# A change to a kernel

A Trainium2 kernel in Tile. Each change is traced through the code before it is run; then its result is given, and at the end why.

## The inputs

From the reference program:

~~~python
D_MODEL = 1024
BATCH = 1
SEQ = 1024
DEPTH = 1
GRID_W = 64
N_HEADS = 8
HEAD_DIM = 64
ATTN_W = N_HEADS * HEAD_DIM
NA_WIN_H = 8
NA_WIN_W = 16
SSM_W = 512
SSM_GROUP = 16
SSM_GROUPS = SSM_W // SSM_GROUP
SSM_STATE = 64
N_DIR = 2
DT_MIN = 1e-3
DT_MAX = 1e-1
LAMBDA_RE_MAX = -1e-4
N_BRANCH = 2
IN_COLS = 3 * ATTN_W + SSM_W + N_BRANCH * D_MODEL
D_FF = 2816
PLE_DIM = 256
RMS_EPS = 1e-6
kernel_name = "hybrid_natten_s5_macaron_block"
~~~

The reference program's inputs, by name, type and shape:

~~~text
x: float32 [1, 1024, 1024]
p: float32 [1, 1, 1024, 256]
ffn1_norm: float32 [1, 1024]
ffn1_w_gate: float32 [1, 1024, 2816]
ffn1_w_up: float32 [1, 1024, 2816]
ffn1_w_down: float32 [1, 2816, 1024]
mix_norm: float32 [1, 1024]
w_in: float32 [1, 1024, 4096]
na_rpb: float32 [1, 8, 15, 31]
ssm_lam_re: float32 [1, 2, 32, 64]
ssm_lam_im: float32 [1, 2, 32, 64]
ssm_log_dt: float32 [1, 2, 32]
ssm_b_re: float32 [1, 2, 32, 64, 16]
ssm_b_im: float32 [1, 2, 32, 64, 16]
ssm_c_re: float32 [1, 2, 32, 16, 64]
ssm_c_im: float32 [1, 2, 32, 16, 64]
ssm_d: float32 [1, 512]
ssm_glu_w: float32 [1, 512, 512]
ssm_glu_b: float32 [1, 512]
w_attn_out: float32 [1, 512, 1024]
w_ssm_out: float32 [1, 512, 1024]
w_out: float32 [1, 1024, 1024]
ffn2_norm: float32 [1, 1024]
ffn2_w_gate: float32 [1, 1024, 2816]
ffn2_w_up: float32 [1, 1024, 2816]
ffn2_w_down: float32 [1, 2816, 1024]
ple_norm: float32 [1, 1024]
ple_w_gate: float32 [1, 1024, 1024]
ple_w_proj: float32 [1, 256, 1024]
final_norm: float32 [1024]
~~~

## The kernel

This version passes the check below.

~~~python
import math
from contextlib import ExitStack, nullcontext
import concourse.bass as bass
import concourse.tile as tile
from concourse import mybir
from concourse._compat import with_exitstack
F32 = mybir.dt.float32
F32R = mybir.dt.float32r
I32 = mybir.dt.int32
AF = mybir.ActivationFunctionType
ALU = mybir.AluOpType
PSUM = bass.MemoryType.PSUM
DRAM = bass.MemoryType.DRAM
P = 128
SEQ = 1024
HT = 512
NF = 22
NK = 8
NH = 8
GRID = 64
L = 8
NCH = SEQ // L
NPAIR = 16
NPD = 32
XP = 2 * (NCH + 1)
XR = NPAIR * XP
KC0 = (0, 8, 24, 40)
KNC = (24, 32, 32, 24)
KVAR = (0, 1, 1, 2)
KF0 = (8, 0, 0, 0)
NEG = -1.0e30
PRI = 300
@with_exitstack
def encoder_block(ctx, tc, I, out):
    nc = tc.nc
    V, A, G, T = nc.vector, nc.scalar, nc.gpsimd, nc.tensor
    sb = ctx.enter_context(tc.tile_pool(name="sb", bufs=1))
    ps = ctx.enter_context(tc.tile_pool(name="ps", bufs=8, space=PSUM))
    dr = ctx.enter_context(tc.tile_pool(name="dr", bufs=1, space=DRAM))
    def const(name, shape, dt=F32):
        return sb.tile(shape, dt, name=name)
    def tl(tag, bufs, shape, dt=F32, name=None):
        return sb.tile(shape, dt, tag=tag, bufs=bufs, name=name or tag)
    BUFS = dict(x=32, st=3, w=12, hid=12, tmp=4)
    def tx(name):
        return tl("x", BUFS["x"], [P, HT], F32R, name)
    def tst(name="st"):
        return tl("st", BUFS["st"], [P, 1024], F32, name)
    def tw(name, shape=(P, 1024), dt=F32R):
        return tl("w", BUFS["w"], list(shape), dt, name)
    def thid(name, shape=(P, HT), dt=F32R):
        return tl("hid", BUFS["hid"], list(shape), dt, name)
    def tmp(name, shape=(P, HT), dt=F32):
        return tl("tmp", BUFS["tmp"], list(shape), dt, name)
    late = {"pool": None}
    def tmq(name, shape=(P, HT)):
        if late["pool"] is None:
            return tmp(name, shape)
        return late["pool"].tile(list(shape), F32, tag="tmq", bufs=8, name=name)
    def bank(name):
        return ps.tile([P, HT], F32, tag="ps", name=name)
    def dtile(name, shape):
        return dr.tile(list(shape), F32, name=name)
    gains = const("gains", [P, 5, NK])
    nc.sync.dma_start(gains, I["gains"])
    ones = const("ones", [P, P])
    V.memset(ones, 1.0 / SEQ)
    eps = const("eps", [P, 1])
    V.memset(eps, 1.0e-6)
    ident = const("ident", [P, P])
    glub = const("glub", [P, 4])
    h_d = dtile("h_d", [P, NK * SEQ])
    u_d = dtile("u_d", [NPD, P, NCH])
    v_d = dtile("v_d", [SEQ, 512])
    o_d = dtile("o_d", [512, SEQ])
    g_d = dtile("g_d", [16, P, SEQ])
    y_d = dtile("y_d", [NPD, P, NCH])
    y2_d = dtile("y2_d", [512, SEQ])
    f_d = dtile("f_d", [NPAIR, P, 512])
    e_d = dtile("e_d", [NPD, P, 384])
    side = {"gen": None, "wait": 0}
    def start(gen):
        side["gen"], side["wait"] = gen, next(gen, None)
        if side["wait"] is None:
            side["gen"] = None
    def tick():
        if side["gen"] is None:
            return
        side["wait"] -= 1
        if side["wait"] <= 0:
            gen, side["gen"] = side["gen"], None
            w = next(gen, None)
            if w is not None:
                side["gen"], side["wait"] = gen, w
    def drain():
        gen, side["gen"] = side["gen"], None
        if gen is not None:
            for _ in gen:
                pass
    def split(hi, lo, src, eng=V):
        A.copy(hi, src)
        return eng.tensor_tensor(lo, src, hi.bitcast(F32), ALU.subtract)
    def loadw(src, eng=V):
        st = tst("wst")
        nc.sync.dma_start(st, src)
        hi, lo = tw("wh"), tw("wl")
        split(hi, lo, st, eng)
        return hi, lo
    def mm3(o, w, wsl, x, first, last):
        (wh, wl), (xh, xl) = w, x
        T.matmul(o, lhsT=wh[:, wsl], rhs=xh, start=first, stop=False)
        T.matmul(o, lhsT=wh[:, wsl], rhs=xl, start=False, stop=False)
        T.matmul(o, lhsT=wl[:, wsl], rhs=xh, start=False, stop=last)
    def ksl(k):
        return slice(k * P, (k + 1) * P)
    def hsl(t):
        return slice(t * HT, (t + 1) * HT)
    whole = {}
    def new_h():
        hb = tl("h", 1, [P, 2 * XR], F32, "hbuf")
        whole["h"] = hb[:, 0:2 * NK * HT].rearrange("p (j t c) -> p j t c", t=2, c=HT)
        return [[hb[:, (2 * j + t) * HT:(2 * j + t + 1) * HT] for t in range(2)] for j in range(NK)]
    mark = {}
    def behind():
        return tc.issue_after(mark["ins"]) if "ins" in mark else nullcontext()
    class Norm:
        def __init__(self, h, t):
            self.h, self.t, self.acc, self.rest, self.n = h, t, None, None, HT
        def add(self, j, eng=G, last=False):
            if last:
                self.rest = tmq("sq", [P, self.n])
                A.activation(self.rest, self.h[j][self.t], AF.Square)
            elif self.acc is None:
                self.acc = thid("acc", [P, self.n], F32)
                A.activation(self.acc, self.h[j][self.t], AF.Square)
            else:
                sq = tmq("sq", [P, self.n])
                A.activation(sq, self.h[j][self.t], AF.Square)
                eng.tensor_tensor(self.acc, self.acc, sq, ALU.add)
        def stat(self, r=None):
            m = bank("ms")[:, 0:self.n]
            T.matmul(m, lhsT=ones, rhs=self.acc, start=True, stop=self.rest is None)
            if self.rest is not None:
                T.matmul(m, lhsT=ones, rhs=self.rest, start=False, stop=True)
            q = tmq("rq", [P, self.n])
            r = thid("rs", [P, self.n], F32) if r is None else r
            A.activation(r, m, AF.Abs_reciprocal_sqrt, bias=eps)
            V.tensor_tensor(q, r, r, ALU.mult)
            V.scalar_tensor_tensor(q, m, eps, q, ALU.add, ALU.mult)
            V.tensor_scalar(q, q, -0.5, 1.5, ALU.mult, ALU.add)
            V.tensor_tensor(r, r, q, ALU.mult)
            self.r = r
        def apply(self, gi, res, every, pool=()):
            for j in range(NK):
                xn = tmq("xn")
                with behind():
                    V.scalar_tensor_tensor(xn, self.h[j][self.t], gains[:, gi, j:j + 1], self.r, ALU.mult, ALU.mult)
                hi, lo = tx("xh"), tx("xl")
                split(hi, lo, xn, G if j in pool else V)
                res.append((hi, lo))
                yield every
    def down(h, t, ws, hid, scale, post=None, leads=(1,) * NK):
        n = len(ws)
        m0 = 0
        for lead in leads:
            os_ = [bank("dn") for _ in range(lead)]
            for i in range(n):
                for m, o in enumerate(os_, m0):
                    mm3(o, ws[i], ksl(m), hid[i, t], i == 0, i == n - 1)
                    tick()
            with tc.high_priority(offset=PRI):
                for m, o in enumerate(os_, m0):
                    V.scalar_tensor_tensor(h[m][t], o, scale, h[m][t], ALU.mult, ALU.add)
            if post is not None:
                for m in range(m0, m0 + lead):
                    post(m)
            m0 += lead
    def down_norm(h, scale, gi, store=None):
        xn = [[], []]
        na, nb = Norm(h, 0), Norm(h, 1)
        def post_a(m):
            na.add(m)
            if store is not None:
                store(m, 0)
        def post_b(m):
            nb.add(m, V if m % 2 else G)
            if store is not None:
                store(m, 1)
        def first():
            yield 11
            na.stat()
            yield 2
            yield from na.apply(gi, xn[0], 2, range(8))
        def second(wait):
            yield wait
            nb.stat()
            yield 1
            yield from nb.apply(gi, xn[1], 1, (1, 3, 5, 7))
        def half(t, ws, hid):
            if t == 0:
                down(h, 0, ws, hid, scale, post_a, (6, 2))
                start(first())
            else:
                down(h, 1, ws, hid, scale, post_b, (6, 2))
                drain()
        return xn, half, second
    def after(n, fn):
        def gen():
            yield n
            fn()
        return gen()
    def chain(*gens):
        for g in gens:
            yield from g
    def ffn(h, xn, wg, wu, wd, first_side, rest_side, last, W0=None, r=None):
        pend = None
        for f0 in range(0, NF, 2):
            hid, W, ws = {}, [], []
            for i in range(2):
                W.append(W0 if f0 + i == 0 and W0 is not None else (loadw(wg[f0 + i]), loadw(wu[f0 + i])))
            if f0 == 0:
                start(first_side)
            for i in range(2):
                ws.append(loadw(wd[f0 + i]))
            for t in range(2):
                for i in range(2):
                    a, b = bank("ga"), bank("up")
                    ab = ((a, W[i][0]), (b, W[i][1]))
                    order = [(o, w, k) for o, w in ab for k in range(NK)]
                    if f0 + t + i == 0:
                        order.sort(key=lambda v: v[2])
                    for o, w, k in order:
                        mm3(o, w, ksl(k), xn[t][k], k == 0, k == NK - 1)
                        tick()
                    with tc.high_priority(offset=PRI):
                        s, pr = tmp("silu"), tmp("prod")
                        if r is None:
                            A.activation(s, a, AF.Silu)
                            V.tensor_tensor(pr, s, b, ALU.mult)
                        else:
                            V.tensor_tensor(s, a, r[t], ALU.mult)
                            V.tensor_tensor(pr, b, r[t], ALU.mult)
                            A.activation(s, s, AF.Silu)
                            V.tensor_tensor(pr, s, pr, ALU.mult)
                        hid[i, t] = (thid("ph"), thid("pl"))
                        mark["ins"] = split(*hid[i, t], pr).ins
                    if pend is not None:
                        down(h, 0, *pend, 0.5)
                        down(h, 1, *pend, 0.5)
                        pend = None
                if f0 == NF - 2:
                    if t == 0:
                        drain()
                    last(t, ws, hid)
            pend = (ws, hid)
            if f0 == 0:
                drain()
                if rest_side is not None:
                    start(rest_side)
    gen = {}
    vecs = []
    def c32(name):
        if not vecs:
            big = thid("pvec", [P, 16, NPD], F32)
            vecs.extend(big[:, i] for i in range(16))
        return vecs.pop()
    def gconst(name, shape):
        return gp.tile(list(shape), F32, name="g_" + name)
    def exp_parts(x, nm):
        k, r, q = c32(nm + "k"), c32(nm + "r"), c32(nm + "q")
        ki = c32(nm + "i").bitcast(I32)
        V.tensor_scalar(x, x, -87.3, 88.0, ALU.max, ALU.min)
        V.tensor_scalar(k, x, 1.4426950408889634, None, ALU.mult)
        V.tensor_scalar(k, k, 12582912.0, None, ALU.add)
        V.tensor_scalar(k, k, -12582912.0, None, ALU.add)
        V.scalar_tensor_tensor(r, k, -0.693359375, x, ALU.mult, ALU.add)
        V.scalar_tensor_tensor(r, k, 2.12194440054690583e-4, r, ALU.mult, ALU.add)
        V.tensor_scalar(q, r, 1.0 / 40320.0, None, ALU.mult)
        for n in range(7, 0, -1):
            V.scalar_tensor_tensor(q, q, 1.0 / math.factorial(n), r, ALU.add, ALU.mult)
        V.tensor_scalar(k, k, 127.0, None, ALU.add)
        V.tensor_copy(ki, k)
        V.tensor_scalar(ki, ki, 23, None, ALU.logical_shift_left)
        return ki.bitcast(F32), q
    def gen_params():
        prm = gconst("prm", [P, 3, NPD])
        nc.sync.dma_start(prm, I["ssm_p"])
        nc.sync.dma_start(ident, I["ident"])
        nc.sync.dma_start(glub, I["glub"])
        lr, li, ld = prm[:, 0], prm[:, 1], prm[:, 2]
        s, q = exp_parts(ld, "d")
        dt = c32("dt")
        V.tensor_tensor(dt, s, q, ALU.mult)
        V.tensor_tensor(dt, dt, s, ALU.add)
        V.tensor_scalar(lr, lr, -1.0e-4, None, ALU.min)
        xr, y = c32("xr"), c32("y")
        V.tensor_tensor(xr, lr, dt, ALU.mult)
        V.tensor_tensor(y, li, dt, ALU.mult)
        s, q = exp_parts(xr, "e")
        e, em1 = c32("e"), c32("em1")
        V.tensor_tensor(q, s, q, ALU.mult)
        V.tensor_tensor(e, q, s, ALU.add)
        V.tensor_scalar(em1, s, -1.0, None, ALU.add)
        V.tensor_tensor(em1, em1, q, ALU.add)
        k = c32("kk")
        V.tensor_scalar(k, y, 1.0 / (2.0 * math.pi), None, ALU.mult)
        V.tensor_scalar(k, k, 12582912.0, None, ALU.add)
        V.tensor_scalar(k, k, -12582912.0, None, ALU.add)
        for c in (-6.28125, -0.0019350051879882812, -3.0199159819e-7):
            V.scalar_tensor_tensor(y, k, c, y, ALU.mult, ALU.add)
        V.tensor_scalar(y, y, -3.1415925, 3.1415925, ALU.max, ALU.min)
        hpi = gconst("hpi", [P, 1])
        V.memset(hpi, math.pi / 2.0)
        s2, c2 = c32("s2"), c32("c2")
        A.activation(s2, y, AF.Sin, scale=0.5)
        A.activation(c2, y, AF.Sin, scale=0.5, bias=hpi)
        cm1, cs, sn = c32("cm1"), c32("cs"), c32("sn")
        V.scalar_tensor_tensor(cm1, s2, -2.0, s2, ALU.mult, ALU.mult)
        V.scalar_tensor_tensor(sn, s2, 2.0, c2, ALU.mult, ALU.mult)
        V.tensor_scalar(cs, cm1, 1.0, None, ALU.add)
        pw = tst("pw")[:, 0:(L + 1) * 2 * NPD].rearrange("p (n r g) -> p n r g", r=2, g=NPD)
        V.memset(pw[:, 0, 0], 1.0)
        V.memset(pw[:, 0, 1], 0.0)
        V.tensor_tensor(pw[:, 1, 0], e, cs, ALU.mult)
        V.tensor_tensor(pw[:, 1, 1], e, sn, ALU.mult)
        nr, den = c32("nr"), c32("den")
        V.tensor_tensor(nr, em1, cs, ALU.mult)
        V.tensor_tensor(nr, nr, cm1, ALU.add)
        ni = pw[:, 1, 1]
        t0, t1 = c32("t0"), c32("t1")
        V.tensor_tensor(den, lr, lr, ALU.mult)
        V.tensor_tensor(t0, li, li, ALU.mult)
        V.tensor_tensor(den, den, t0, ALU.add)
        V.reciprocal(den, den)
        fr, fi = gconst("fr", [P, NPD]), gconst("fi", [P, NPD])
        V.tensor_tensor(fr, nr, lr, ALU.mult)
        V.tensor_tensor(t0, ni, li, ALU.mult)
        V.tensor_tensor(fr, fr, t0, ALU.add)
        V.tensor_tensor(fr, fr, den, ALU.mult)
        V.tensor_tensor(fi, ni, lr, ALU.mult)
        V.tensor_tensor(t1, nr, li, ALU.mult)
        V.tensor_tensor(fi, fi, t1, ALU.subtract)
        V.tensor_tensor(fi, fi, den, ALU.mult)
        tq = thid("tq", [P, 4, NPD], F32)
        n = 1
        while n < L:
            a0, a1 = pw[:, 1:n + 1, 0], pw[:, 1:n + 1, 1]
            b0 = pw[:, n:n + 1, 0].broadcast_to([P, n, NPD])
            b1 = pw[:, n:n + 1, 1].broadcast_to([P, n, NPD])
            d0, d1 = pw[:, n + 1:2 * n + 1, 0], pw[:, n + 1:2 * n + 1, 1]
            tt = tq[:, 0:n]
            V.tensor_tensor(d0, a0, b0, ALU.mult)
            V.tensor_tensor(tt, a1, b1, ALU.mult)
            V.tensor_tensor(d0, d0, tt, ALU.subtract)
            V.tensor_tensor(d1, a0, b1, ALU.mult)
            V.tensor_tensor(tt, a1, b0, ALU.mult)
            V.tensor_tensor(d1, d1, tt, ALU.add)
            n *= 2
        pg = gconst("pg", [P, 2, NPD, L])
        pe = gconst("pe", [P, 2, NPD, L + 1])
        for ri in range(2):
            for d in range(2):
                src = pw[:, :, ri, d::2].rearrange("p n g -> p g n")
                for n in range(L + 1):
                    r = n if d == 0 else L - n
                    G.tensor_copy(pe[:, ri, d::2, r:r + 1], src[:, :, n:n + 1])
                    if n < L:
                        s_ = L - 1 - n if d == 0 else n
                        G.tensor_copy(pg[:, ri, d::2, s_:s_ + 1], src[:, :, n:n + 1])
        rho = const("rho", [P, 2, NPD])
        V.tensor_copy(rho[:, 0], pw[:, L, 0])
        V.tensor_copy(rho[:, 1], pw[:, L, 1])
        rhoi = const("rhoi", [P, 2, NPD])
        V.tensor_copy(rhoi[:, 0], pw[:, L, 1])
        V.tensor_scalar(rhoi[:, 1], pw[:, L, 1], -1.0, None, ALU.mult)
        gen.update(fr=fr, fi=fi, pg=pg, pe=pe, rho=rho, rhoi=rhoi)
        dk = gconst("dk", [32, NPAIR])
        dm = gconst("dm", [32, 16])
        nc.sync.dma_start(dk, I["ssm_d"])
        nc.sync.dma_start(dm, I["dmask"])
        gen.update(dk=dk, dm=dm)
    def gen_pair(pr):
        pd = slice(2 * pr, 2 * pr + 2)
        bc = gp.tile([P, 4, 2, 16], F32, tag="bc", bufs=1, name="bc")
        nc.sync.dma_start(bc, I["ssm_bc"][pr])
        bb = gp.tile([P, 2, 2, 16], F32, tag="bb", bufs=1, name="bb")
        t16 = gp.tile([P, 2, 16], F32, tag="t16", bufs=1, name="t16")
        fr = gen["fr"][:, pd].unsqueeze(2).broadcast_to([P, 2, 16])
        fi = gen["fi"][:, pd].unsqueeze(2).broadcast_to([P, 2, 16])
        def cmul(o0, o1, a0, a1, b0, b1, t, neg=False):
            G.tensor_tensor(o0, a0, b0, ALU.mult)
            G.tensor_tensor(t, a1, b1, ALU.mult)
            G.tensor_tensor(o0, o0, t, ALU.subtract)
            G.tensor_tensor(o1, a0, b1, ALU.mult)
            G.tensor_tensor(t, a1, b0, ALU.mult)
            if neg:
                G.tensor_tensor(o1, o1, t, ALU.add)
                G.tensor_scalar(o1, o1, -1.0, None, ALU.mult)
            else:
                G.tensor_tensor(o1, o1, t, ALU.add)
        cmul(bb[:, 0], bb[:, 1], fr, fi, bc[:, 0], bc[:, 1], t16)
        gm = gp.tile([P, 2, 2, L, 16], F32, tag="gm", bufs=1, name="gm")
        tg = gp.tile([P, 2, L + 1, 16], F32, tag="tg", bufs=1, name="tg")
        def pb(k, ri, n):
            return gen[k][:, ri, pd].unsqueeze(3).broadcast_to([P, 2, n, 16])
        def ib(ap, n):
            return ap.unsqueeze(2).broadcast_to([P, 2, n, 16])
        cmul(gm[:, 0], gm[:, 1], pb("pg", 0, L), pb("pg", 1, L), ib(bb[:, 0], L), ib(bb[:, 1], L), tg[:, :, 0:L])
        em = gp.tile([P, 2, 2, L + 1, 16], F32, tag="em", bufs=1, name="em")
        cmul(em[:, 0], em[:, 1], pb("pe", 0, L + 1), pb("pe", 1, L + 1), ib(bc[:, 2], L + 1), ib(bc[:, 3], L + 1), tg, neg=True)
        for g in range(2):
            for r in range(2):
                for d in range(2):
                    n0 = 1 - d
                    nc.sync.dma_start(e_d[2 * pr + g, r * 64:(r + 1) * 64, (1 + d) * P:(2 + d) * P],
                                      em[g * 64:(g + 1) * 64, r, d, n0:n0 + L].rearrange("p n o -> p (n o)"))
        bd = gp.tile([P, 2, 2, 32], F32, tag="bd", bufs=1, name="bd")
        G.memset(bd, 0.0)
        G.tensor_copy(bd[0:64, :, :, 0:16], bb[0:64])
        G.tensor_copy(bd[64:128, :, :, 16:32], bb[64:128])
        return lambda: gen_pair_products(pr, gm, em, bd)
    def gen_pair_products(pr, gm, em, bd):
        tp = bank("tp")
        for d in range(2):
            for ri in range(2):
                T.transpose(tp[:, (2 * d + ri) * P:(2 * d + ri + 1) * P],
                            gm[:, ri, d].rearrange("p s i -> p (s i)"), ident)
        fm = tst("fm")[:, 0:512]
        for d in range(2):
            A.copy(fm[:, d * 256:(d + 1) * 256].rearrange("p (g r q) -> p g r q", g=2, r=2),
                   tp[:, d * 256:(d + 1) * 256].rearrange("p (r g q) -> p g r q", g=2, r=2))
        nc.scalar.dma_start(f_d[pr], fm)
        kp = bank("kp")
        for d, (o, lag) in enumerate(((128, 0), (0, 1))):
            for ri in range(2):
                T.matmul(kp[0:32, o:o + P], lhsT=bd[:, ri, d],
                         rhs=em[:, ri, d, lag:lag + L].rearrange("p n o -> p (n o)"),
                         start=(ri == 0), stop=(ri == 1))
        ka = gp.tile([32, 240], F32, tag="ka", bufs=1, name="ka")
        V.tensor_copy(ka[:, 0:128], kp[0:32, 0:128])
        V.tensor_copy(ka[:, 128:240], kp[0:32, 144:256])
        V.tensor_tensor(ka[:, 112:128], ka[:, 112:128], kp[0:32, 128:144], ALU.add)
        V.scalar_tensor_tensor(ka[:, 112:128], gen["dm"], gen["dk"][:, pr:pr + 1], ka[:, 112:128], ALU.mult, ALU.add)
        for s in range(L):
            nc.sync.dma_start(e_d[2 * pr:2 * pr + 2, s * 16:(s + 1) * 16, 0:P],
                              ka[:, (L - 1 - s) * 16:(L - 1 - s) * 16 + P])
    gp_cm = tc.tile_pool(name="gp", bufs=1)
    gp = gp_cm.__enter__()
    h = new_h()
    rr = [gp.tile([P, HT], F32, name=f"rr{t}") for t in range(2)]
    n0 = [Norm(h, 0), Norm(h, 1)]
    xg = [[], []]
    def scaled(t, j):
        hi, lo = tx("xh"), tx("xl")
        A.activation(hi, h[j][t], AF.Copy, scale=gains[:, 0, j:j + 1])
        V.scalar_tensor_tensor(lo, h[j][t], gains[:, 0, j:j + 1], hi.bitcast(F32), ALU.mult, ALU.subtract)
        xg[t].append((hi, lo))
        n0[t].add(j)
    W0 = [loadw(I["wg1"][0])]
    for j in range(NK):
        nc.sync.dma_start(h[j][0], I["xT"][ksl(j), hsl(0)])
        scaled(0, j)
        if j == 0:
            W0.append(loadw(I["wu1"][0]))
    for j in range(NK):
        nc.sync.dma_start(h[j][1], I["xT"][ksl(j), hsl(1)])
    def early():
        yield 14
        n0[0].stat(rr[0])
        for j in range(NK):
            scaled(1, j)
        yield 26
        n0[1].stat(rr[1])
    def gen_all():
        gen_params()
        yield 30
        for pr in range(NPAIR):
            fin = gen_pair(pr)
            yield 30
            fin()
            yield 26
    def store_h(m, t):
        nc.scalar.dma_start(h_d[:, (2 * m + t) * HT:(2 * m + t + 1) * HT], h[m][t])
    u, last, u_second = down_norm(h, 0.5, 1, store_h)
    ffn(h, xg, I["wg1"], I["wu1"], I["wd1"], early(), gen_all(), last, W0, rr)
    gp_cm.__exit__(None, None, None)
    win = I["win"]
    ap_cm = tc.tile_pool(name="ap", bufs=1)
    ap_ = ap_cm.__enter__()
    def proj(w, t, name):
        o = bank(name)
        for k in range(NK):
            mm3(o, w, ksl(k), u[t][k], k == 0, k == NK - 1)
            tick()
        return o
    X = tl("h", 1, [P, 2 * XR], F32, "X")
    Xt = X[:, 0:1]
    xten, xoff, xps = Xt.tensor, Xt.offset, Xt.ap[0]
    def xap(off, dims):
        return bass.AP(tensor=xten, offset=xoff + off, ap=[list(xps)] + [list(d) for d in dims])
    Xv = X.rearrange("p (r g n) -> p r g n", r=2, g=NPAIR)
    def load_u(pr):
        ut = thid("ut", [P, 2, NCH], F32)
        nc.sync.dma_start(ut, u_d[2 * pr:2 * pr + 2].rearrange("g p c -> p g c"))
        return ut
    def inject_load(pr):
        fm = thid("fmi", [P, HT], F32)
        nc.sync.dma_start(fm, f_d[pr])
        return load_u(pr), fm
    def inject(pr, ut, fm):
        o = bank("inj")
        for g in range(2):
            for d in range(2):
                T.matmul(o[:, (2 * g + d) * NCH:(2 * g + d + 1) * NCH], lhsT=fm[:, (2 * d + g) * P:(2 * d + g + 1) * P],
                         rhs=ut[:, g], start=True, stop=True)
        for g in range(2):
            for r in range(2):
                dst = Xv[g * 64:(g + 1) * 64, r, pr, 1:1 + 2 * NCH]
                src = o[r * 64:(r + 1) * 64, g * 256:(g + 1) * 256]
                if g == r:
                    A.copy(dst, src)
                else:
                    V.tensor_copy(dst, src)
    def coef(k):
        return gen[k].rearrange("p r (g d) -> p r g d", d=2)
    rr0 = coef("rho")[:, 0:1].broadcast_to([P, 2, NPAIR, 2])
    rri = coef("rhoi")
    sc1 = const("sc1", [P, 2, NPAIR, 2])
    sc2 = const("sc2", [P, 2, NPAIR, 2])
    scan = {"c": 0}
    def scan_steps(n):
        for c in range(scan["c"], min(scan["c"] + n, NCH)):
            def at(off, r=None):
                dims = [[XP, NPAIR], [257 - 2 * off, 2]]
                if r is None:
                    return xap(off, [[XR, 2]] + dims)
                return xap(off + r * XR, dims)
            V.tensor_tensor(sc1, at(c), rr0, ALU.mult)
            V.tensor_tensor(sc2, at(c), rri, ALU.mult)
            V.tensor_tensor(sc1, sc1, at(c + 1), ALU.add)
            V.tensor_tensor(at(c + 1, 0), sc1[:, 0], sc2[:, 1], ALU.add)
            V.tensor_tensor(at(c + 1, 1), sc1[:, 1], sc2[:, 0], ALU.add)
            scan["c"] = c + 1
    def ssm_out(pr):
        ms = []
        for g in range(2):
            em = thid("emi", [P, 4, NCH], F32)
            nc.sync.dma_start(em[:, 0:3].rearrange("p a b -> p (a b)"), e_d[2 * pr + g])
            nc.sync.dma_start(em[:, 3], u_d[2 * pr + g])
            ms.append(em)
        xs = tw("xs", [P, 2, 2, NCH], F32)
        for g in range(2):
            for r in range(2):
                for d in range(2):
                    sd = Xv[g * 64:(g + 1) * 64, r, pr, d * (NCH + 2):d * (NCH + 2) + NCH]
                    (A.copy if g == r else V.tensor_copy)(xs[r * 64:(r + 1) * 64, g, d], sd)
        def go():
            o = bank("yo")
            for g in range(2):
                oo = o[:, g * NCH:(g + 1) * NCH]
                T.matmul(oo, lhsT=ms[g][:, 0], rhs=ms[g][:, 3], start=True, stop=False)
                for d in range(2):
                    T.matmul(oo, lhsT=ms[g][:, 1 + d], rhs=xs[:, g, d], start=False, stop=(d == 1))
            ys = tmp("ys", [P, 2, NCH])
            A.copy(ys, o[:, 0:2 * NCH].rearrange("p (g c) -> p g c", g=2))
            nc.scalar.dma_start(y_d[2 * pr:2 * pr + 2].rearrange("g p c -> p g c"), ys)
        return go
    rowm = const("rowm", [P, 2, 12])
    colm = const("colm", [P, 3, 32])
    nc.sync.dma_start(rowm, I["rowm"])
    nc.sync.dma_start(colm, I["colm"])
    vdr = v_d.rearrange("(r c) d -> r c d", c=GRID)
    qkv = {}
    vld, tabs = {}, {}
    def qk_proj(hp, wq, wk):
        qs, kh, kl = [], [], []
        for t in range(2):
            o = proj(wq, t, "q")
            for i in range(2):
                if t == 0:
                    qs.append(tw("qs"))
                src = o[i * 64:(i + 1) * 64].rearrange("p (r b c) -> p r b c", r=8, b=4)
                hs, ls = slice(i * 64, (i + 1) * 64), slice((1 - i) * 64, (2 - i) * 64)
                def view(sl):
                    return qs[i][sl, hsl(t)].rearrange("p (b r c) -> p r b c", b=4, r=8)
                A.copy(view(hs), src)
                V.tensor_tensor(view(ls), src, view(hs).bitcast(F32), ALU.subtract)
        for t in range(2):
            o = proj(wk, t, "k")
            for i in range(2):
                if t == 0:
                    kh.append(tw("kh"))
                    kl.append(tw("kl"))
                hs, ls = slice(i * 64, (i + 1) * 64), slice((1 - i) * 64, (2 - i) * 64)
                A.activation(kh[i][hs, hsl(t)], o[hs], AF.Copy, scale=0.125)
                A.activation(kh[i][ls, hsl(t)], o[hs], AF.Copy, scale=0.125)
                for s_ in (hs, ls):
                    V.scalar_tensor_tensor(kl[i][s_, hsl(t)], o[hs], 0.125, kh[i][hs, hsl(t)].bitcast(F32),
                                           ALU.mult, ALU.subtract)
        for i in range(2):
            qkv[2 * hp + i] = (qs[i], kh[i], kl[i])
    def load_v(hd, cb):
        n = 4 * KNC[cb]
        vf = tmp("vf", [P, 4, 64])
        for g in range(4):
            nc.sync.dma_start(vf[0:n, g],
                              vdr[4 * g:4 * g + 4, KC0[cb]:KC0[cb] + KNC[cb], hd * 64:(hd + 1) * 64])
        hl = thid("vhl", [P, 2, 4, 64])
        A.copy(hl[0:n, 0], vf[0:n])
        V.tensor_tensor(hl[0:n, 1], vf[0:n], hl[0:n, 0].bitcast(F32), ALU.subtract)
        vld[hd, cb] = hl
    def make_tabs(hd, rb):
        bt = ap_.tile([P, 12, 32], F32, tag="bt", bufs=1, name="bt")
        e0 = 4 - 4 * rb
        nc.sync.dma_start(bt.rearrange("p r c -> p (r c)"), I["rpbw"][hd, :, e0 * 32:(e0 + 12) * 32])
        row = tmp("row", [P, 12, 32])
        G.tensor_tensor(row, bt,
                        rowm[:, rb].unsqueeze(2).broadcast_to([P, 12, 32]), ALU.add)
        res = []
        for v in range(3):
            n, f0 = (24, 32, 24)[v], (8, 0, 0)[v]
            tb = ap_.tile([P, 12, 32], F32, tag="tb", bufs=3, name="tb")
            G.tensor_tensor(tb[:, :, 0:n], row[:, :, f0:f0 + n],
                            colm[:, v, f0:f0 + n].unsqueeze(1).broadcast_to([P, 12, n]), ALU.add)
            res.append(tb)
        tabs[hd, rb] = res
    def attn_scores(hd, rb, cb):
        q, kh, kl = qkv[hd]
        n = KNC[cb]
        nk = 12 * n
        qv = q[:, rb * HT + cb * P:rb * HT + (cb + 1) * P]
        def kv(kt):
            return kt.rearrange("p (r c) -> p r c", c=GRID)[:, 4 * rb:4 * rb + 12, KC0[cb]:KC0[cb] + n]
        s3 = bank("s")[:, 0:nk].rearrange("p (r c) -> p r c", c=n)
        T.matmul(s3, lhsT=qv, rhs=kv(kh), start=True, stop=False)
        T.matmul(s3, lhsT=qv, rhs=kv(kl), start=False, stop=True)
        sm = ap_.tile([P, 384], F32, tag="sm", bufs=3, name="sm")[:, 0:nk]
        st = ap_.tile([P, 4], F32, tag="stat", bufs=4, name="stat")
        V.tensor_tensor_reduce(out=sm.rearrange("p (r c) -> p r c", c=n), in0=s3,
                               in1=tabs[hd, rb][KVAR[cb]][:, :, 0:n], scale=-1.0, scalar=3.0e38,
                               op0=ALU.add, op1=ALU.min, accum_out=st[:, 0:1])
        A.activation(sm, sm, AF.Exp, bias=st[:, 0:1], scale=-1.0, accum_out=st[:, 1:2])
        V.reciprocal(st[:, 2:3], st[:, 1:2])
        G.tensor_scalar(sm, sm, st[:, 2:3], None, ALU.mult)
        return sm
    def attn_turn(cb, sm):
        kp = 4 * KNC[cb]
        tp = bank("pt")
        for g in range(3):
            T.transpose(tp[0:kp, ksl(g)], sm[:, g * kp:(g + 1) * kp], ident)
        ph = ap_.tile([P, 384], F32R, tag="ph", bufs=2, name="pth")
        pl = ap_.tile([P, 384], F32R, tag="pl", bufs=2, name="ptl")
        A.copy(ph[0:kp], tp[0:kp, 0:384])
        V.tensor_tensor(pl[0:kp], tp[0:kp, 0:384], ph[0:kp].bitcast(F32), ALU.subtract)
        return ph, pl
    def attn_values(hd, rb, cb, O, ph, pl):
        kp = 4 * KNC[cb]
        hl = vld[hd, cb]
        oo = O[0:64, ksl(cb)]
        for g in range(3):
            vh, vl = hl[0:kp, 0, rb + g], hl[0:kp, 1, rb + g]
            T.matmul(oo, lhsT=vh, rhs=ph[0:kp, ksl(g)], start=(g == 0), stop=False)
            T.matmul(oo, lhsT=vh, rhs=pl[0:kp, ksl(g)], start=False, stop=False)
            T.matmul(oo, lhsT=vl, rhs=ph[0:kp, ksl(g)], start=False, stop=(g == 2))
        if cb == 3:
            ot = tmp("ot")
            A.copy(ot[0:64].rearrange("p (r b c) -> p b r c", r=8, b=4),
                   O[0:64].rearrange("p (b r c) -> p b r c", b=4, r=8))
            nc.scalar.dma_start(o_d[hd * 64:(hd + 1) * 64, hsl(rb)], ot[0:64])
    ydr = y_d.rearrange("g (t o) c -> g o t c", o=16)
    glu = {}
    def glu_load(m):
        yt = tst("yt")
        yv = yt.rearrange("p (t c) -> p t c", t=L)
        for g in range(8):
            nc.sync.dma_start(yv[g * 16:(g + 1) * 16], ydr[8 * m + g])
        yg = tw("yg", dt=F32)
        A.activation(yg, yt, AF.Gelu_apprx_tanh)
        glu[m] = yg
    def glu_split(t):
        glu["x"] = []
        for m in range(4):
            hi, lo = thid("yh"), thid("yl")
            split(hi, lo, glu[m][:, hsl(t)])
            glu["x"].append((hi, lo))
    def glu_w(m):
        st = tmp("wgs")
        nc.sync.dma_start(st, I["wglu"][m])
        hi, lo = thid("wgh"), thid("wgl")
        split(hi, lo, st)
        glu.setdefault("w", []).append((hi, lo))
    def glu_out(m, t):
        o = bank("glu")
        wm = glu["w"].pop(0)
        if 4 * t + m < 6:
            glu_w((m + 2) % 4)
        for k in range(4):
            mm3(o, wm, ksl(k), glu["x"][k], k == 0, k == 3)
        sg = tmp("sg")
        A.activation(sg, o, AF.Sigmoid, bias=glub[:, m:m + 1])
        V.tensor_tensor(sg, sg, glu[m][:, hsl(t)], ALU.mult)
        nc.scalar.dma_start(y2_d[ksl(m), hsl(t)], sg)
    stored = set()
    def mixer_side():
        yield from u_second(14)
        yield 8
        for r in range(2):
            V.memset(Xv[:, r, :, 0:1], 0.0)
            V.memset(Xv[:, r, :, XP - 1:XP], 0.0)
        ld = {}
        for pr in range(NPAIR):
            if pr in (0, 8):
                while pr // 4 not in stored:
                    yield 1
                yield 8
                ld[pr] = inject_load(pr)
                yield 8
            if pr % 8 < 7:
                ld[pr + 1] = inject_load(pr + 1)
            inject(pr, *ld.pop(pr))
            yield 3
        while 0 not in qkv:
            scan_steps(1)
            yield 1
        units = [(hd, rb, cb) for hd in range(NH) for rb in range(2) for cb in range(4)]
        n = len(units)
        for cb in range(4):
            load_v(0, cb)
        make_tabs(0, 0)
        scan_steps(4)
        yield 4
        sms, pts, O = {}, {}, {}
        so = {}
        SO = 49
        for j in range(n + 3):
            if j < n:
                hd, rb, cb = units[j]
                while hd not in qkv:
                    yield 1
                if cb == 0 and j > 0:
                    make_tabs(hd, rb)
                sms[j] = attn_scores(hd, rb, cb)
            if 0 <= j - 2 < n:
                pts[j - 2] = attn_turn(units[j - 2][2], sms.pop(j - 2))
            if 0 <= j - 3 < n:
                hd, rb, cb = units[j - 3]
                if cb == 0:
                    O[hd, rb] = bank("O")
                attn_values(hd, rb, cb, O[hd, rb], *pts.pop(j - 3))
                if rb == 1 and hd + 1 < NH:
                    load_v(hd + 1, cb)
            scan_steps(2)
            if j >= SO:
                p = j - SO
                if p == 0:
                    scan_steps(NCH)
                if p < NPAIR:
                    so[p] = ssm_out(p)
                if 0 <= p - 2 < NPAIR:
                    so.pop(p - 2)()
            yield 4 if j < SO else 3
        yield 4
        for m in range(4):
            glu_load(m)
        glu_w(0)
        glu_w(1)
        yield 12
        for t in range(2):
            glu_split(t)
            yield 4
            for m in range(4):
                glu_out(m, t)
                yield 4
    start(mixer_side())
    def gate_tile(w, m, t):
        o = proj(w, t, "gt")
        gs = tmp("gs")
        A.copy(gs, o)
        nc.sync.dma_start(g_d[m, :, hsl(t)], gs)
    for m0 in range(0, 4, 2):
        W = [loadw(win[12 + m0]), loadw(win[13 + m0])]
        Wx = [loadw(win[16]), loadw(win[17])] if m0 == 0 else []
        su = [tst("su"), tst("su")]
        for t in range(2):
            for i in range(2):
                o = proj(W[i], t, "sin")
                A.copy(su[i].rearrange("p (s c) -> p c s", s=L)[:, t * 64:(t + 1) * 64, :],
                       o.rearrange("p (c s) -> p c s", s=L))
            for i, w in enumerate(Wx):
                gate_tile(w, i, t)
        for i in range(2):
            for g in range(8):
                nc.sync.dma_start(u_d[8 * (m0 + i) + g].rearrange("(s i) c -> i s c", s=L),
                                  su[i][g * 16:(g + 1) * 16].rearrange("i (s c) -> i s c", s=L))
            stored.add(m0 + i)
    Wv = [loadw(I["wv"][i]) for i in range(4)]
    for tt in range(NK):
        o = bank("v")
        t, c0 = tt // 4, (tt % 4) * P
        for k in range(NK):
            wh, wl = (w[:, hsl(k % 2)] for w in Wv[k // 2])
            xh, xl = (x[:, c0:c0 + P] for x in u[t][k])
            T.matmul(o, lhsT=xh, rhs=wh, start=(k == 0), stop=False)
            T.matmul(o, lhsT=xh, rhs=wl, start=False, stop=False)
            T.matmul(o, lhsT=xl, rhs=wh, start=False, stop=(k == NK - 1))
            tick()
        vs = tmp("vs")
        A.copy(vs, o)
        nc.scalar.dma_start(v_d[tt * P:(tt + 1) * P, :], vs)
    def load_br(t):
        res = ([], [])
        for b in range(2):
            for k in range(4):
                st = tmp("br")
                hi, lo = tx("bh"), tx("bl")
                if b == 0:
                    nc.sync.dma_start(st, o_d[ksl(k), hsl(t)])
                    split(hi, lo, st)
                else:
                    nc.sync.dma_start(st.rearrange("p (s c) -> p s c", s=L),
                                      y2_d[ksl(k)].rearrange("p (s c) -> p s c", s=L)[:, :, t * 64:(t + 1) * 64])
                    sv = st.rearrange("p (s c) -> p c s", s=L)
                    hv, lv = (x.rearrange("p (c s) -> p c s", s=L) for x in (hi, lo))
                    split(hv, lv, sv)
                res[b].append((hi, lo))
        return res
    gm = 2
    for hp in range(4):
        wq, wk = loadw(win[hp]), loadw(win[4 + hp])
        w = loadw(win[16 + gm])
        qk_proj(hp, wq, wk)
        n = 2 if hp < 3 else 6
        for i in range(n):
            wn = loadw(win[17 + gm]) if i < n - 1 else None
            for t in range(2):
                gate_tile(w, gm, t)
            gm += 1
            w = wn
    W = [loadw(win[16 + m]) for m in (14, 15)]
    for i in range(2):
        gate_tile(W[i], 14 + i, 0)
    drain()
    oy = [load_br(0)]
    for i in range(2):
        gate_tile(W[i], 14 + i, 1)
    oy.append(load_br(1))
    ap_cm.__exit__(None, None, None)
    late["pool"] = ctx.enter_context(tc.tile_pool(name="lt", bufs=1))
    h = new_h()
    for t in range(2):
        for j in range(NK):
            nc.sync.dma_start(h[j][t], h_d[:, (2 * j + t) * HT:(2 * j + t + 1) * HT])
    xn, last, second = down_norm(h, 1.0, 2)
    pend = None
    for m0 in range(0, NK, 2):
        W = [loadw(I["was"][m0 + i]) for i in range(2)]
        ws = [loadw(I["wout"][m0 + i]) for i in range(2)]
        hid = {}
        for t in range(2):
            for i in range(2):
                m = m0 + i
                os_, gts = [], []
                for b in range(2):
                    gt = tmp("gt")
                    nc.sync.dma_start(gt, g_d[8 * b + m, :, hsl(t)])
                    A.activation(gt, gt, AF.Sigmoid)
                    o = bank("br")
                    for k in range(4):
                        mm3(o, W[i], ksl(4 * b + k), oy[t][b][k], k == 0, k == 3)
                        tick()
                    os_.append(o)
                    gts.append(gt)
                with tc.high_priority(offset=PRI):
                    for o, gt in zip(os_, gts):
                        V.tensor_tensor(gt, o, gt, ALU.mult)
                    V.tensor_tensor(gts[0], gts[0], gts[1], ALU.add)
                    hid[i, t] = (thid("mh"), thid("ml"))
                    mark["ins"] = split(*hid[i, t], gts[0]).ins
                if pend is not None:
                    down(h, 0, *pend, 1.0)
                    down(h, 1, *pend, 1.0)
                    pend = None
            if m0 == NK - 2:
                last(t, ws, hid)
        pend = (ws, hid)
    pn, last, p_second = down_norm(h, 0.5, 3)
    ffn(h, xn, I["wg2"], I["wu2"], I["wd2"], second(14), None, last)
    start(p_second(8))
    phl = {}
    for k in range(2):
        st = tst("pst")
        nc.sync.dma_start(st, I["pT"][ksl(k)])
        hi, lo = tw("pph"), tw("ppl")
        split(hi, lo, st)
        for t in range(2):
            phl[k, t] = (hi[:, hsl(t)], lo[:, hsl(t)])
    wpp = [loadw(I["wpp"][i]) for i in range(2)]
    QT = HT // 2
    parts = [(0, 0, HT), (1, 0, QT), (1, QT, HT)]
    class Fin(Norm):
        def __init__(self, part):
            t, c0, c1 = parts[part]
            self.h = [[hj[t][:, c0:c1]] for hj in h]
            self.t, self.acc, self.rest, self.n = 0, None, None, c1 - c0
            self.osl = slice(t * HT + c0, t * HT + c1)
    fin = [Fin(i) for i in range(3)]
    def embed(m, part, w):
        t, c0, c1 = parts[part] if part < 3 else (1, 0, HT)
        n = c1 - c0
        a, b = bank("pg")[:, 0:n], bank("pp")[:, 0:n]
        for k in range(2):
            mm3(b, wpp[m // 4], ksl((m % 4) * 2 + k), [x[:, c0:c1] for x in phl[k, t]], k == 0, k == 1)
            tick()
        for k in range(NK):
            mm3(a, w, ksl(k), [x[:, c0:c1] for x in pn[t][k]], k == 0, k == NK - 1)
            tick()
        s = tmp("ps", [P, n])
        hm = h[m][t][:, c0:c1]
        A.activation(s, a, AF.Sigmoid)
        V.tensor_tensor(s, s, b, ALU.mult)
        V.tensor_tensor(hm, hm, s, ALU.add)
        for i in ((1, 2) if part == 3 else (part,)):
            fin[i].add(m, V if m >= NK - 2 else G, m == NK - 1 and part == 2)
    def finish(part):
        f = fin[part]
        f.stat()
        for j in range(NK):
            if j < 3:
                G.tensor_tensor(f.h[j][0], f.h[j][0], f.r, ALU.mult)
            else:
                V.scalar_tensor_tensor(f.h[j][0], f.h[j][0], gains[:, 4, j:j + 1], f.r, ALU.mult, ALU.mult)
        t, c0, c1 = parts[part]
        for j0, j1 in ((3, 5), (0, 2), (5, 7), (2, 3), (7, 8)):
            nc.sync.dma_start(out.rearrange("(j p) c -> p j c", p=P)[:, j0:j1, f.osl], whole["h"][:, j0:j1, t, c0:c1])
    w0 = [loadw(I["wpg"][m]) for m in range(2)]
    for part in (0, 3):
        for m in range(2):
            embed(m, part, w0[m])
    drain()
    for m in range(2, NK - 2):
        w = loadw(I["wpg"][m])
        for part in (0, 3):
            embed(m, part, w)
    w0 = [loadw(I["wpg"][m]) for m in range(NK - 2, NK)]
    for part in range(3):
        for j in range(3):
            A.activation(fin[part].h[j][0], fin[part].h[j][0], AF.Copy, scale=gains[:, 4, j:j + 1])
        for m in range(2):
            embed(NK - 2 + m, part, w0[m])
        drain()
        if part < 2:
            start(after((16, 13)[part], lambda part=part: finish(part)))
    finish(2)
def _layout(x, p, ffn1_norm, ffn1_w_gate, ffn1_w_up, ffn1_w_down, mix_norm, w_in, na_rpb,
            ssm_lam_re, ssm_lam_im, ssm_log_dt, ssm_b_re, ssm_b_im, ssm_c_re, ssm_c_im,
            ssm_d, ssm_glu_w, ssm_glu_b, w_attn_out, w_ssm_out, w_out,
            ffn2_norm, ffn2_w_gate, ffn2_w_up, ffn2_w_down,
            ple_norm, ple_w_gate, ple_w_proj, final_norm):
    import numpy as np
    def a(v):
        return np.asarray(v)
    def tiles(w):
        k, n = w.shape
        return w.reshape(k // P, P, n // P, P).transpose(2, 1, 0, 3).reshape(n // P, P, k)
    def gain(g):
        return a(g).reshape(NK, P).T
    w_in = a(w_in)[0]
    d = {"xT": a(x)[0].T, "pT": a(p)[0, 0].T}
    d["gains"] = np.stack([gain(ffn1_norm), gain(mix_norm), gain(ffn2_norm), gain(ple_norm), gain(final_norm)], 1)
    for n, (wg, wu, wd) in (("1", (ffn1_w_gate, ffn1_w_up, ffn1_w_down)), ("2", (ffn2_w_gate, ffn2_w_up, ffn2_w_down))):
        d["wg" + n], d["wu" + n] = tiles(a(wg)[0]), tiles(a(wu)[0])
        d["wd" + n] = a(wd)[0].reshape(NF, P, 1024)
    d["win"] = tiles(w_in)
    d["wv"] = w_in[:, 1024:1536].reshape(4, 2, P, 512).transpose(0, 2, 1, 3).reshape(4, P, 1024)
    d["was"] = np.concatenate([tiles(a(w_attn_out)[0]), tiles(a(w_ssm_out)[0])], 2)
    d["wout"] = a(w_out)[0].reshape(NK, P, 1024)
    d["wglu"] = tiles(a(ssm_glu_w)[0])
    d["glub"] = a(ssm_glu_b)[0].reshape(4, P).T
    d["wpg"] = tiles(a(ple_w_gate)[0])
    d["wpp"] = tiles(a(ple_w_proj)[0]).reshape(2, 4, P, 256).transpose(0, 2, 1, 3).reshape(2, P, 1024)
    def par(v):
        v = np.broadcast_to(a(v), (2, 32, 64)).reshape(2, 16, 2, 64)
        return v.transpose(2, 3, 1, 0).reshape(P, NPD)
    d["ssm_p"] = np.stack([par(a(ssm_lam_re)[0]), par(a(ssm_lam_im)[0]), par(a(ssm_log_dt)[0][:, :, None])], 1)
    def bmat(v):
        return v.reshape(2, 16, 2, 64, 16).transpose(1, 2, 3, 0, 4).reshape(16, P, 2, 16)
    cm = [a(c)[0].transpose(0, 1, 3, 2) for c in (ssm_c_re, ssm_c_im)]
    d["ssm_bc"] = np.stack([bmat(a(ssm_b_re)[0]), bmat(a(ssm_b_im)[0]), bmat(cm[0]), bmat(cm[1])], 2)
    d["ssm_d"] = a(ssm_d)[0].reshape(16, 32).T
    d["dmask"] = np.tile(np.eye(16, dtype=np.float32), (2, 1))
    d["ident"] = np.eye(P, dtype=np.float32)
    pad = np.zeros((NH, 23, 47), np.float32)
    pad[:, 4:19, 8:39] = a(na_rpb)[0]
    rr, cc = np.arange(8), np.arange(16)
    e, f = np.arange(16), np.arange(32)
    er = e[None, :] - rr[:, None] + 7
    fc = f[None, :] - cc[:, None] + 15
    d["rpbw"] = pad[:, er[:, None, :, None], fc[None, :, None, :]].reshape(NH, P, 512)
    r = 8 * np.arange(2)[:, None, None] + rr[None, :, None]
    kr = 4 * np.arange(2)[:, None, None] + np.arange(12)[None, None, :]
    rs = np.clip(r - 4, 0, 8)
    rm = np.where((kr >= rs) & (kr < rs + 8), 0.0, NEG).astype(np.float32)
    d["rowm"] = np.broadcast_to(rm.transpose(1, 0, 2)[:, None], (8, 16, 2, 12)).reshape(P, 2, 12)
    cbv = np.array([0, 1, 3])
    c = 16 * cbv[:, None, None] + cc[None, :, None]
    kc = (np.array([0, 8, 40]) - np.array([8, 0, 0]))[:, None, None] + f[None, None, :]
    cs = np.clip(c - 8, 0, 48)
    cmk = np.where((kc >= cs) & (kc < cs + 16), 0.0, NEG).astype(np.float32)
    d["colm"] = np.broadcast_to(cmk.transpose(1, 0, 2)[None], (8, 16, 3, 32)).reshape(P, 3, 32)
    return {k: np.ascontiguousarray(v) for k, v in d.items()}
def build(nc, shapes):
    ins = {k: nc.dram_tensor("in_" + k, s, F32, kind="ExternalInput").ap() for k, s in shapes.items()}
    out = nc.dram_tensor("outT", (1024, SEQ), F32, kind="ExternalOutput").ap()
    with tile.TileContext(nc, schedule_with_timeline_sim=True) as tc:
        with tc.manual_schedule(engines={mybir.EngineType.PE}):
            encoder_block(tc, ins, out)
def kernel(**inputs):
    import numpy as np
    import concourse.bacc as bacc
    from concourse.bass_utils import run_bass_kernel_spmd
    arrays = _layout(**inputs)
    nc = bacc.Bacc("TRN2", target_bir_lowering=False, num_devices=1)
    build(nc, {k: v.shape for k, v in arrays.items()})
    r = run_bass_kernel_spmd(nc, [{"in_" + k: v for k, v in arrays.items()}], core_ids=[0])
    return np.ascontiguousarray(r.results[0]["outT"].T)[None]
~~~

## The check

Each version is built for the chip and then run in the instruction-level simulator with its race detector on. The run must end, and the outputs must be finite and agree with the reference within bounds. A version can fail by a data race, a semaphore race, a deadlock, NaN or inf, wrong values, a read of memory that it has not written, or a refusal by the build. The simulator fills memory that was never written with NaN and refuses most reads of bytes that still belong to an earlier tile. Tile gives a tile its slot at its first write; tiles of one tag take their slots in the order in which the code first writes them, while other ready work may be reordered; a deadlock over slots is found when the kernel is built.

## Change 1, to the kernel above

~~~diff
--- before.py
+++ after.py
@@ -731,7 +731,7 @@
         yield 4
         sms, pts, O = {}, {}, {}
         so = {}
-        SO = 49
+        SO = 51
         for j in range(n + 3):
             if j < n:
                 hd, rb, cb = units[j]
~~~

### Trace

1. The diff has one hunk, in `mixer_side`: `SO = 49` becomes `SO = 51`. It alters the unit index at which `ssm_out(p)` begins and at which `yield 4 if j < SO else 3` changes. Touched by it: the dict `so`, tags `hid` (`emi`), `w` (`xs`), `tmp` (`ys`), `ps` (`yo`), and the DRAM tile `y_d`. No shape, operand or pool size changes.

2. The loop bounds come first. `units` covers 8 heads × 2 row blocks × 4 column blocks, so n = 64, and `for j in range(n + 3)` runs j = 0 to 66. This bound is not linked to `SO`. With 49, the last p was 66 − 49 = 17. With 51, it is 66 − 51 = 15.

3. Does the attention pipeline change? Scores run for j = 0..63, turns for j = 2..65, values for j = 3..66. None of these reads `SO`. They stay complete, and `load_v` and `make_tabs` keep their places. This part closes.

4. Is the scan finished before the first `ssm_out`? `while 0 not in qkv` makes some steps, then 4, then `scan_steps(2)` on each trip. At p = 0, j = 51, `scan_steps(NCH)` runs up to min(c + 128, 128), so every step has been issued before `so[0] = ssm_out(0)`. `Xv` is fully written in program order before the `xs` copies read it, and Tile tracks the dependency. This closes too.

5. Next, the `so` pipeline by hand. At j = 51, p = 0: `so[0]` is made and p − 2 = −2 pops nothing. At j = 53, p = 2: `so[2]` is made and `so.pop(0)()` runs. At j = 60, p = 9: `so[9]` is made and `so.pop(7)()` runs. At j = 66, p = 15: `so[15]` is made and `so.pop(13)()` runs. The loop then ends. All sixteen `ssm_out` calls occur, but the closures run only for 0..13.

6. Are `so[14]` and `so[15]` called later? After the loop the code is `yield 4`, then `for m in range(4): glu_load(m)`. No line there mentions `so`, and the dict is local to `mixer_side`. `drain()` only exhausts the generator, so it cannot call the two stored closures. With 49, the trips p = 16 and p = 17 popped 14 and 15; those trips no longer exist.

7. What the lost closures wrote: `go` computes the `yo` bank, copies it to `ys`, and issues `nc.scalar.dma_start(y_d[2 * pr:2 * pr + 2]...)`. For pr = 14 and 15 that is `y_d[28:30]` and `y_d[30:32]`. A search for other writers of `y_d` finds none: it is created by `dtile("y_d", [NPD, P, NCH])` and written only in `go`. So four of 32 blocks, 4 × 128 × 128 fp32 values, stay unwritten.

8. Who reads them? `glu_load(m)` does `nc.sync.dma_start(yv[g * 16:(g + 1) * 16], ydr[8 * m + g])` for g = 0..7. For m = 0 the blocks are 0..7, for m = 2 they are 16..23, all written. For m = 3 they are 24..31: blocks 24..27 come from pr = 12 and 13, while g = 4..7 read blocks 28..31, which nothing wrote. The access is inside the tensor but takes unwritten DRAM.

9. Could the omission instead jam slots? The `emi` tiles (`ms`) and `xs` for 14 and 15 are written, and their matmul readers are never issued. A tile's release depends on the accessors that exist, here the DMAs and copies, so their `hid` and `w` slots still come free. The two `yo` banks and `ys` tiles are never created. No cycle appears.

10. Downstream of the read: partitions 64..127 of `yt` for m = 3 are filled from those blocks, `A.activation(yg, yt, AF.Gelu_apprx_tanh)` takes them, and `glu_split(t)` feeds them as moving operands to every `glu_out`. By the code, what comes from them goes through `y2_d` into the residual, so the omission cannot be masked.

11. Weighing: the scan, attention and slots hold. The certain fault, on every schedule, is that `glu_load(3)` reads blocks 28..31 of `y_d` with no writer. That read precedes any NaN at the output. The forecast is a failure as a read of never-written memory, with NaN from the same bytes as the nearest alternative.

Verdict before the run: it reads memory that it has not written, or goes out of bounds (chance of passing: 2 in 100).

### Result

The version produced NaN or inf.

~~~text
NonfiniteError: y_d_78 has 16384 nan elements, 100%
~~~

## Trying a fix

Steps 6 to 8 found this fault. In the message, y_d_78 is the tile `y_d`, and 16384 is one block, 128 × 128 values; 100% fits `glu_load(3)` reading a block from 28..31, likely block 28 at g = 4. The loop needs trips through j = 68.

~~~diff
--- before.py
+++ after.py
@@ -733,5 +733,5 @@
         so = {}
         SO = 51
-        for j in range(n + 3):
+        for j in range(max(n + 3, SO + NPAIR + 2)):
             if j < n:
                 hd, rb, cb = units[j]
~~~

The bound becomes max(67, 69) = 69, so j = 67 and 68 pop `so[14]` and `so[15]`, and all 32 blocks of `y_d` get a writer before `glu_load`. The attention guards stay false there and `scan_steps(2)` does nothing. The risk is the tail's shifted interleaving with the gate tiles in tags `w` and `tmp`; at most three `xs` are pending, as with 49, so a slot deadlock looks unlikely. Chance of passing: 92 in 100.

The patched version passed the check.

The pass confirms that calling the closures for pairs 14 and 15 before `glu_load` removes the NaN, and that no slot deadlock came; the patched version was not run on a chip. It cures the fault and keeps `SO = 51`. Trips 67 and 68 carry no attention work beside the SSM output. By the code, calling the two remaining closures between the loop and `glu_load` should mend it too; that was not run.

## Why change 1 failed

Every closure that `ssm_out` returns must be called before `glu_load` reads the blocks of `y_d` that it writes. The rule comes from the code: `go` alone writes that tile, and the loop bound was not tied to `SO`. Before the change, `SO = 49` protected these lines, because its last pop, of pair 15, fell exactly on the last trip, j = 66.

On a chip (not run) four blocks would hold whatever DRAM held, so the GLU input would be wrong.

The trace in hindsight. The cause was right. The failure class was not: step 11 forecast "a failure as a read of never-written memory", while the check reported NaN in `y_d`, which step 11 named as "the nearest alternative".

Steps 5 to 8 decided it, and they hold.

Step 9's doubt about slots is settled: the failing version got far enough to report NaN, so no build deadlock came first, and the patched version passed.

To carry over. When a start index or lag of a software-pipelined Python loop is moved, recount the last trip and confirm that every deferred closure is still called, in the loop or after it, before a later load reads what it writes.
